# A change to a kernel

A Trainium2 kernel in Tile. Each change is traced through the code before it is run; then its result is given, and at the end why.

## The inputs

From the reference program:

~~~python
D_MODEL = 1024
BATCH = 1
SEQ = 256
DEPTH = 2
D_MIX = D_MODEL
CONV_CH = D_MIX // 2
SGU_CH = D_MIX - CONV_CH
CONV_GROUPS = 8
SGU_HEADS = 4
SGU_HEAD_DIM = SGU_CH // SGU_HEADS
CONV_WIDTH = 31
CHUNK = 128
D_IN = 2 * CONV_CH + 2 * SGU_CH
D_FF = 2816
N_EXPERTS = 8
TOP_K = 2
N_DENSE = (DEPTH + 1) // 2
N_MOE = DEPTH // 2
EPS = 1e-6
kernel_name = "hybrid_conv_gmlp_moe_block"
_drawn_inputs = setup_inputs
def setup_inputs(seed: int = 0) -> dict:
    key = jax.random.key(seed)
    ks = jax.random.split(key, 24)
    nrm = lambda k, shp, s: jax.random.normal(k, shp, jnp.float32) * s
    L = DEPTH
    return {
        "x": nrm(ks[0], (BATCH, SEQ, D_MODEL), 1.0),
        "norm_mix": 1.0 + nrm(ks[1], (L, D_MODEL), 0.05),
        "w_in": nrm(ks[2], (L, D_MODEL, D_IN), D_MODEL ** -0.5),
        "conv_w": nrm(ks[3], (L, CONV_WIDTH, 1, CONV_CH), CONV_WIDTH ** -0.5),
        "conv_b": nrm(ks[4], (L, CONV_CH), 0.02),
        "conv_ng": 1.0 + nrm(ks[5], (L, CONV_CH), 0.05),
        "conv_nb": nrm(ks[6], (L, CONV_CH), 0.02),
        "sgu_ng": 1.0 + nrm(ks[7], (L, SGU_CH), 0.05),
        "sgu_nb": nrm(ks[8], (L, SGU_CH), 0.02),
        "sgu_w": nrm(ks[9], (L, SGU_HEADS, CHUNK, CHUNK), CHUNK ** -0.5),
        "sgu_b": 1.0 + nrm(ks[10], (L, SGU_HEADS, CHUNK), 0.1),
        "w_out": nrm(ks[11], (L, D_MIX, D_MODEL), D_MIX ** -0.5),
        "norm_ffn": 1.0 + nrm(ks[12], (L, D_MODEL), 0.05),
        "ffn_wg": nrm(ks[13], (N_DENSE, D_MODEL, D_FF), D_MODEL ** -0.5),
        "ffn_wu": nrm(ks[14], (N_DENSE, D_MODEL, D_FF), D_MODEL ** -0.5),
        "ffn_wd": nrm(ks[15], (N_DENSE, D_FF, D_MODEL), D_FF ** -0.5),
        "moe_router": nrm(ks[16], (N_MOE, D_MODEL, N_EXPERTS), D_MODEL ** -0.5),
        "moe_wg": nrm(ks[17], (N_MOE, N_EXPERTS, D_MODEL, D_FF), D_MODEL ** -0.5),
        "moe_wu": nrm(ks[18], (N_MOE, N_EXPERTS, D_MODEL, D_FF), D_MODEL ** -0.5),
        "moe_wd": nrm(ks[19], (N_MOE, N_EXPERTS, D_FF, D_MODEL), D_FF ** -0.5),
        "norm_final": 1.0 + nrm(ks[20], (D_MODEL,), 0.05),
    }
def setup_inputs(seed=0):
    import zlib
    import numpy as np
    out = dict(_drawn_inputs(seed))
    spreads = {}
    factors = {'conv_nb': 3.632, 'sgu_nb': 3.929}
    for name, (base, spread) in spreads.items():
        noise = np.random.default_rng([zlib.crc32(name.encode()), seed]).standard_normal(out[name].shape)
        drawn = base * np.exp(spread * noise) if base else spread * noise
        out[name] = __import__('jax').numpy.asarray(drawn.astype(out[name].dtype))
    for name, factor in factors.items():
        out[name] = (out[name] * factor).astype(out[name].dtype)
    return out
~~~

## The kernel

This version passes the check below. Parts that the changes do not touch are left out, as marked.

~~~python
from contextlib import ExitStack
import concourse.bass as bass
import concourse.tile as tile
from concourse import mybir
from concourse._compat import with_exitstack
F32 = mybir.dt.float32
F32R = mybir.dt.float32r
I32 = mybir.dt.int32
AF = mybir.ActivationFunctionType
OP = mybir.AluOpType
AX = mybir.AxisListType
PSUM = bass.MemoryType.PSUM
P = 128
S = 256
NT = 2
D = 1024
KD = D // P
# ... lines 18 to 22 left out
KF = FF // P
E = 8
EPS = 1e-6
CHUNKS = [(0, 512), (512, 512), (1024, 512), (1536, 512), (2048, 512), (2560, 256)]
# ... lines 27 to 39 left out
):
    nc = tc.nc
    V = nc.vector
    A = nc.scalar
    G = nc.gpsimd
    T = nc.tensor
    consts = ctx.enter_context(tc.tile_pool(name="consts", bufs=1))
    rawp = ctx.enter_context(tc.tile_pool(name="raw", bufs=RAW_BUFS))
    splitp = ctx.enter_context(tc.tile_pool(name="split", bufs=SPLIT_BUFS))
    mmp = ctx.enter_context(tc.tile_pool(name="mm", bufs=6, space=PSUM))
    trp = ctx.enter_context(tc.tile_pool(name="tr", bufs=2, space=PSUM))
    xs = consts.tile([P, NT, D], F32, name="xs")
    xv = x[0].rearrange("(t p) d -> p t d", p=P)
    for t in range(NT):
        nc.sync.dma_start(xs[:, t], xv[:, t])
    def mm_tile(name):
        return mmp.tile([P, 512], F32, name=name, tag="mm")
    def tr_tile(name="ptr"):
        return trp.tile([P, 512], F32, name=name, tag="tr")
    units = []
    def col_units(w, c0, n, native=()):
        wv = w.rearrange("(k p) f -> p k f", p=P)
        per = 2048 // n
        ids = []
        for k0 in range(0, KD, per):
            for h in ((2,) if k0 // per in native else (0, 1)):
                ids.append(len(units))
                units.append((wv[:, k0:k0 + per, c0:c0 + n], h, n))
        return ids
    def row_units(w, k0, k1, native=False):
        wv = w.rearrange("(k p) f -> p k f", p=P)
        ids = []
        for k in range(k0, k1, 2):
            for h in ((2,) if native else (0, 1)):
                ids.append(len(units))
                units.append((wv[:, k:k + 2, :], h, D))
        return ids
    plan = {}
    for l in range(2):
        for hf in range(2):
            plan[l, "gate", hf] = col_units(w_in[l], 512 + hf * 256, 256, NATIVE[f"gate{hf}"])
            plan[l, "a", hf] = col_units(w_in[l], hf * 256, 256, NATIVE[f"a{hf}"])
        for nm, c0 in (("v", 1536), ("u", 1024)):
            plan[l, nm] = col_units(w_in[l], c0, 512, NATIVE[nm])
        plan[l, "og"] = row_units(w_out[l], 4, 8, True)
        plan[l, "oc"] = row_units(w_out[l], 0, 4, True)
        if l == 0:
            for ci, (c0, n) in enumerate(CHUNKS):
                plan["fg", ci] = col_units(ffn_wg[0], c0, n)
                plan["fu", ci] = col_units(ffn_wu[0], c0, n)
            plan["fd"] = row_units(ffn_wd[0], 0, KF)
    for e in range(E):
        for ci, (c0, n) in enumerate(CHUNKS):
            plan["mg", e, ci] = col_units(moe_wg[0, e], c0, n)
            plan["mu", e, ci] = col_units(moe_wu[0, e], c0, n)
        plan["md", e] = row_units(moe_wd[0, e], 0, KF)
    st = dict(next=0, raw=None)
    ready = {}
    def unit_next():
        i = st["next"]
        st["next"] += 1
        ap, h, n = units[i]
        if h != 1:
            st["raw"] = rawp.tile([P, 2048], F32, name="wraw")
            nc.sync.dma_start(st["raw"].rearrange("p (k f) -> p k f", f=n), ap)
        if h == 2:
            ready[i] = (st["raw"], None)
            return
        src = st["raw"][:, h * 1024:(h + 1) * 1024]
        hi = splitp.tile([P, 1024], F32R, name="whi")
        lo = splitp.tile([P, 1024], F32R, name="wlo")
        A.activation(hi, src, AF.Copy)
        V.tensor_sub(lo, src, hi.bitcast(F32))
        ready[i] = (hi, lo)
    def unit(i):
        while st["next"] <= min(i + AHEAD, len(units) - 1):
            unit_next()
        return ready.pop(i)
    bg = []
    def pump(n):
        for _ in range(min(n, len(bg))):
            bg.pop(0)()
    def passes(bank, n, w, lo, xs_, c, t, first, last):
        sl = slice(t * P, (t + 1) * P)
        if lo is None:
            T.matmul(bank, xs_[2][:, c, sl], w, start=first, stop=last)
        else:
            T.matmul(bank, xs_[0][:, c, sl], w, start=first, stop=False)
            T.matmul(bank, xs_[0][:, c, sl], lo, start=False, stop=False)
            T.matmul(bank, xs_[1][:, c, sl], w, start=False, stop=last)
    def proj(ids, n, xs_, banks, pumps=0):
        k = 0
        for i in ids:
            hi, lo = unit(i)
            for q in range((2048 if lo is None else 1024) // n):
                for t, b in enumerate(banks):
                    ws = slice(q * n, (q + 1) * n)
                    passes(b[:, :n], n, hi[:, ws], None if lo is None else lo[:, ws], xs_, k, t, k == 0, k == KD - 1)
                k += 1
            pump(pumps)
    def down(ids, k0, as_, banks, first, last, pumps=0):
        k = k0
        for j, i in enumerate(ids):
            hi, lo = unit(i)
            nq = 2 if lo is None else 1
# ... lines 145 to 160 stand in the diff
    G.memset(ident, 0.0)
    G.affine_select(out=ident, in_=ident, compare_op=OP.not_equal, fill=1.0, base=0,
                    pattern=[[-1, P]], channel_multiplier=1)
    trim = consts.tile([P, P], F32, name="trim")
    G.memset(trim, 1.0)
    G.affine_select(out=trim, in_=trim, compare_op=OP.is_ge, fill=0.0, base=0,
                    pattern=[[1, P]], channel_multiplier=-1)
    ones = consts.tile([P, P], F32, name="ones")
    G.memset(ones, 1.0)
    blk = consts.tile([P, P], F32, name="blk")
    G.memset(blk, 0.0)
    G.memset(blk[0:64, 0:64], 1.0 / 64)
    G.memset(blk[64:128, 64:128], 1.0 / 64)
    cen = consts.tile([P, P], F32, name="cen")
    V.tensor_sub(cen, ident, blk)
    setup = tc.alloc_tile_pool(name="setup", bufs=1)
    rows = setup.tile([64, P], F32, name="rows")
    nc.scalar.dma_start(rows[0:16], norm_mix.rearrange("l (k p) -> (l k) p", p=P))
    nc.scalar.dma_start(rows[16:32], norm_ffn.rearrange("l (k p) -> (l k) p", p=P))
    nc.scalar.dma_start(rows[32:40], conv_b.rearrange("l (k p) -> (l k) p", p=P))
    nc.scalar.dma_start(rows[40:48], conv_ng.rearrange("l (k p) -> (l k) p", p=P))
    nc.scalar.dma_start(rows[48:56], conv_nb.rearrange("l (k p) -> (l k) p", p=P))
    nc.scalar.dma_start(rows[56:64], sgu_b.rearrange("l h t -> (l h) t"))
    crow = setup.tile([W * NC4, 2, P], F32, name="crow")
    nc.scalar.dma_start(crow, conv_w.rearrange("l w o (k p) -> (w o k) l p", p=P))
    vt = consts.tile([P, 64], F32, name="vt")
    cwt = consts.tile([P, 2, W * NC4], F32, name="cwt")
    ps = tr_tile()
    T.transpose(ps[:, :64], rows, ident[:64, :64])
    for l in range(2):
        T.transpose(ps[:, 64 + 128 * l:64 + 128 * l + W * NC4], crow[:, l], ident[:W * NC4, :W * NC4])
    A.activation(vt, ps[:, :64], AF.Copy)
    for l in range(2):
        A.activation(cwt[:, l], ps[:, 64 + 128 * l:64 + 128 * l + W * NC4], AF.Copy)
    setup.release()
    gfin = consts.tile([P, D], F32, name="gfin")
    nc.scalar.dma_start(gfin, bass.AP(tensor=norm_final.tensor, offset=norm_final.offset, ap=[[0, P], [1, D]]))
    smallp = ctx.enter_context(tc.tile_pool(name="small", bufs=2))
    def rsqrt(o, v, n):
        t = smallp.tile([P, 16], I32, name="rs_t")
        y = smallp.tile([P, 16], F32, name="rs_y")
        z = smallp.tile([P, 16], F32, name="rs_z")
        t, y, z = t[:, :n], y[:, :n], z[:, :n]
        V.tensor_scalar(t, v.bitcast(I32), 1, None, op0=OP.logical_shift_right)
        V.tensor_scalar(y.bitcast(I32), t, -1.0, float(0x5F3759DF), op0=OP.mult, op1=OP.add)
        for i in range(3):
            V.tensor_tensor(z, y, y, op=OP.mult)
            V.scalar_tensor_tensor(z, z, -0.5, v, op0=OP.mult, op1=OP.mult)
            V.scalar_tensor_tensor(o if i == 2 else y, z, 1.5, y, op0=OP.add, op1=OP.mult)
    def rms(pool):
        sq = pool.tile([P, D], F32, name="sq_scr", tag="scr")
        ms = smallp.tile([P, NT], F32, name="ms")
        va = smallp.tile([P, NT], F32, name="rms_v")
        r = smallp.tile([P, NT], F32, name="rstd")
        for t in range(NT):
            A.activation(sq, xs[:, t], AF.Square, accum_out=ms[:, t:t + 1])
        V.tensor_scalar(va, ms, 1.0 / D, EPS, op0=OP.mult, op1=OP.add)
        rsqrt(r, va, NT)
        return r
    def transpose_pair(src, k2):
        ps = tr_tile()
        for q in range(2):
            for t in range(NT):
                T.transpose(ps[:, q * S + t * P:q * S + (t + 1) * P], src[:, t, (2 * k2 + q) * P:(2 * k2 + q + 1) * P], ident)
        return ps
    def x_transposed(pool, g0, full):
        xh = pool.tile([P, KD, S], F32R, name="xh")
        xl = pool.tile([P, KD, S], F32R, name="xl")
        xf = pool.tile([P, KD, S], F32, name="xf") if full else None
        for k2 in range(KD // 2):
            ps = transpose_pair(xs, k2)
            for q in range(2):
                k = k2 * 2 + q
                g = vt[:, g0 + k:g0 + k + 1]
                src = ps[:, q * S:(q + 1) * S]
                A.activation(xh[:, k], src, AF.Copy, scale=g)
                V.scalar_tensor_tensor(xl[:, k], src, g, xh[:, k].bitcast(F32), op0=OP.mult, op1=OP.subtract)
                if full:
                    A.activation(xf[:, k], src, AF.Copy, scale=g)
        return xh, xl, xf
    def split_ps(h, l, ps):
        A.activation(h, ps, AF.Copy)
        V.tensor_sub(l, ps, h.bitcast(F32))
    def mixer(l):
        with ExitStack() as c2:
            pool = c2.enter_context(tc.tile_pool(name=f"mix{l}", bufs=1))
            xt = x_transposed(pool, 8 * l, True)
            r = rms(pool)
# ... lines 249 to 252 left out
            for i, g in enumerate((sgu_ng, sgu_nb)):
                nc.scalar.dma_start(sgb[:, i], bass.AP(tensor=g.tensor, offset=g.offset + l * C, ap=[[0, P], [1, C]]))
            cpad = pool.tile([P, NC4, PAD + S], F32, name="cpad")
            G.memset(cpad[:, :, :PAD], 0.0)
# ... lines 257 to 260 left out
            acc = pool.tile([P, NC4, S], F32, name="acc")
            xc = pool.tile([P, NC4, S], F32, name="xc")
            sqc = pool.tile([P, NC4, S], F32, name="sqc", tag="scr")
            y = pool.tile([P, KD, S], F32, name="y")
            def taps(cc, w):
                on_act = w > 0 and w <= ACT_TAPS
                def f():
                    col = w * NC4 + cc
                    if on_act:
                        pr = pool.tile([P, 2, S], F32, name="pr", bufs=2)
                        for q in range(2):
                            A.activation(pr[:, q], cpad[:, cc + q, w:w + S], AF.Copy, scale=cwt[:, l, col + q:col + q + 1])
                        V.tensor_tensor(acc[:, cc:cc + 2], acc[:, cc:cc + 2], pr, op=OP.add)
                        return
                    for q in range(2):
                        c = cc + q
                        wv = cwt[:, l, col + q:col + q + 1]
                        src = cpad[:, c, w:w + S]
                        if w == 0:
                            V.tensor_scalar(acc[:, c], src, wv, vt[:, 32 + 4 * l + c:33 + 4 * l + c], op0=OP.mult, op1=OP.add)
                        else:
                            V.scalar_tensor_tensor(acc[:, c], src, wv, acc[:, c], op0=OP.mult, op1=OP.add)
                return f
            def conv_norm(c0, m):
                def f():
                    n = 4 * m
                    for c in range(c0, c0 + m):
                        ps = tr_tile("pcen")
                        T.matmul(ps[:, :S], cen, acc[:, c], start=True, stop=True)
                        A.activation(sqc[:, c], ps[:, :S], AF.Square)
                        A.activation(xc[:, c], ps[:, :S], AF.Copy)
                    ps = tr_tile("pvar")
                    for q in range(m):
                        for t in range(NT):
                            o = q * 4 + t * 2
                            T.matmul(ps[:, o:o + 2], sqc[:, c0 + q, t * P:(t + 1) * P], blk[:, 0:128:64], start=True, stop=True)
                    va = smallp.tile([P, 8], F32, name="cvar")
                    rs = smallp.tile([P, 8], F32, name="crs")
                    V.tensor_scalar(va[:, :n], ps[:, :n], EPS, None, op0=OP.add)
                    rsqrt(rs[:, :n], va[:, :n], n)
                    rb = smallp.tile([P, 8, 64], F32, name="crb", bufs=1)
                    A.activation(rb[:, :n], rs[:, :n, None].to_broadcast([P, n, 64]), AF.Copy)
                    ps = tr_tile("prb")
                    for q in range(m):
                        for t in range(NT):
                            o = q * 4 + t * 2
                            T.transpose(ps[:, q * S + t * P:q * S + (t + 1) * P], rb[:, o:o + 2], ident)
                    V.tensor_tensor(xc[:, c0:c0 + m], xc[:, c0:c0 + m], ps[:, :m * S].rearrange("p (c s) -> p c s", c=m), op=OP.mult)
                    for c in range(c0, c0 + m):
                        i = 4 * l + c
                        A.activation(y[:, c], xc[:, c], AF.Silu, scale=vt[:, 40 + i:41 + i], bias=vt[:, 48 + i:49 + i])
                return f
            for hf in range(2):
                cs = slice(hf * 256, (hf + 1) * 256)
                bk = [mm_tile("zg") for _ in range(NT)]
                proj(plan[l, "gate", hf], 256, xt, bk, pumps=PUMPS["g1"])
                for t in range(NT):
                    A.activation(sig[:, t, cs], bk[t][:, :256], AF.Sigmoid, scale=r[:, t:t + 1])
                bk = [mm_tile("za") for _ in range(NT)]
                proj(plan[l, "a", hf], 256, xt, bk, pumps=PUMPS["a1"])
                for t in range(NT):
                    V.scalar_tensor_tensor(cg[:, t, cs], bk[t][:, :256], r[:, t:t + 1], sig[:, t, cs], op0=OP.mult, op1=OP.mult)
                ps = transpose_pair(cg, hf)
                A.activation(cpad[:, 2 * hf:2 * hf + 2, PAD:], ps.rearrange("p (c s) -> p c s", c=2), AF.Copy)
                bg.extend(taps(2 * hf, w) for w in range(W))
                bg.append(conv_norm(2 * hf, 2))
            bk = [mm_tile("zv") for _ in range(NT)]
            proj(plan[l, "v"], 512, xt, bk, pumps=PUMPS["v"])
            for t in range(NT):
                A.activation(v[:, t], bk[t], AF.Gelu, scale=r[:, t:t + 1])
            ps = tr_tile()
            for h in range(4):
                T.transpose(ps[:, h * P:(h + 1) * P], swr[:, h], ident)
            V.tensor_tensor(wst, ps.rearrange("p (h t) -> p h t", h=4),
                            trim[:, None, :].to_broadcast([P, 4, P]), op=OP.mult)
            st6 = smallp.tile([P, 8, 6], F32, name="st6")
            mv = smallp.tile([P, 8, 2], F32, name="mv")
            for i in range(8):
                t, h = divmod(i, 4)
                V.bn_stats(st6[:, i], v[:, t, h * P:(h + 1) * P])
                V.bn_aggr(mv[:, i], st6[:, i])
            va = smallp.tile([P, 8], F32, name="vva")
            rv = smallp.tile([P, 8], F32, name="rv")
            nb = smallp.tile([P, 8], F32, name="nb")
            V.tensor_scalar(va, mv[:, :, 1], EPS, None, op0=OP.add)
            rsqrt(rv, va, 8)
            V.scalar_tensor_tensor(nb, mv[:, :, 0], -1.0, rv, op0=OP.mult, op1=OP.mult)
            for i in range(8):
                t, h = divmod(i, 4)
                A.activation(v[:, t, h * P:(h + 1) * P], v[:, t, h * P:(h + 1) * P], AF.Identity,
                             scale=rv[:, i:i + 1], bias=nb[:, i:i + 1])
            for i in range(2):
                V.tensor_tensor(v, v, sgb[:, i, None, :].to_broadcast([P, NT, C]), op=(OP.mult, OP.add)[i])
            bk = [mm_tile("zu") for _ in range(NT)]
            proj(plan[l, "u"], 512, xt, bk, pumps=PUMPS["u"])
            for t in range(NT):
                A.activation(u[:, t], bk[t], AF.Gelu, scale=r[:, t:t + 1])
            for t in range(NT):
                sp = mm_tile("sp")
                for h in range(4):
                    T.matmul(sp[:, h * P:(h + 1) * P], wst[:, h], v[:, t, h * P:(h + 1) * P], start=True, stop=True)
                for h in range(4):
                    sl = slice(h * P, (h + 1) * P)
                    V.scalar_tensor_tensor(u[:, t, sl], sp[:, sl], vt[:, 56 + 4 * l + h:57 + 4 * l + h], u[:, t, sl],
                                           op0=OP.add, op1=OP.mult)
            for c2_ in range(2):
                ps = transpose_pair(u, c2_)
                A.activation(y[:, 4 + c2_ * 2:6 + c2_ * 2], ps.rearrange("p (c s) -> p c s", c=2), AF.Copy)
            bk = [[mm_tile("wo") for _ in range(2)] for _ in range(NT)]
            down(plan[l, "og"], 4, (None, None, y), bk, True, False, pumps=PUMPS["og"])
            pump(len(bg))
            down(plan[l, "oc"], 0, (None, None, y), bk, False, True)
            for h in range(2):
                for t in range(NT):
# ... lines 375 to 381 stand in the diff
        else:
            A.activation(sg[:, :n], pg[:, :n], AF.Silu, scale=g_scale)
            V.scalar_tensor_tensor(sg[:, :n], pu[:, :n], g_scale, sg[:, :n], op0=OP.mult, op1=OP.mult)
        return sg
    def dense():
        with ExitStack() as c2:
            pool = c2.enter_context(tc.tile_pool(name="ffn", bufs=1))
            xt = x_transposed(pool, 16, False)
            r = rms(pool)
            ah = pool.tile([P, KF, S], F32R, name="ah")
            al = pool.tile([P, KF, S], F32R, name="al")
            def transposes(ci, sgs):
                c0, n = CHUNKS[ci]
                for j2 in range(n // 256):
                    ps = tr_tile()
                    for q in range(2):
                        for t in range(NT):
                            o = j2 * 256 + q * P
                            T.transpose(ps[:, q * S + t * P:q * S + (t + 1) * P], sgs[t][:, o:o + P], ident)
                    k = c0 // P + j2 * 2
                    split_ps(ah[:, k:k + 2], al[:, k:k + 2], ps.rearrange("p (c s) -> p c s", c=2))
            pend = None
            for ci, (c0, n) in enumerate(CHUNKS):
                pg = [mm_tile("pg") for _ in range(NT)]
                proj(plan["fg", ci], n, xt, pg)
                if pend is not None:
                    transposes(*pend)
                pu = [mm_tile("pu") for _ in range(NT)]
                proj(plan["fu", ci], n, xt, pu)
                pend = (ci, [act_unit(pool, n, pg[t], pu[t], r[:, t:t + 1], "sg") for t in range(NT)])
            bk = [[mm_tile("pd") for _ in range(2)] for _ in range(NT)]
            ids = plan["fd"]
            down(ids[:4], 0, (ah, al), bk, True, False)
            transposes(*pend)
            down(ids[4:], 4, (ah, al), bk, False, True)
            for h in range(2):
                for t in range(NT):
                    sl = slice(h * 512, (h + 1) * 512)
                    V.tensor_tensor(xs[:, t, sl], xs[:, t, sl], bk[t][h], op=OP.add)
    def moe():
        with ExitStack() as c2:
# ... lines 423 to 429 stand in the diff
            cint = pool.tile([P, 1], I32, name="cint")
            pool = tc.alloc_tile_pool(name="route", bufs=1)
            gffn = pool.tile([P, D], F32, name="gffn")
# ... lines 433 to 439 stand in the diff
                            pattern=[[1, E], [-1, E]], channel_multiplier=0)
            trs = pool.tile([P, P], F32, name="trs")
# ... lines 442 to 495 stand in the diff
            V.tensor_reduce(l12[:, 0], sc, axis=AX.X, op=OP.add)
            V.tensor_tensor(sc, lg, top2, op=OP.mult)
# ... lines 498 to 503 stand in the diff
            V.tensor_scalar(g12[:, 1], dl, -0.5, 0.5, op0=OP.mult, op1=OP.add)
            for t in range(NT):
                V.tensor_scalar(gate[:, t], top1[:, t], g12[:, 0, t:t + 1], None, op0=OP.mult)
                V.scalar_tensor_tensor(gate[:, t], top2[:, t], g12[:, 1, t:t + 1], gate[:, t], op0=OP.mult, op1=OP.add)
            pc = tr_tile("pcnt")
            for t in range(NT):
                T.matmul(pc[:, 0:E], ones, sel[:, t], start=(t == 0), stop=(t == NT - 1))
            cmax = pool.tile([P, 1], F32, name="cmax")
            V.tensor_reduce(cmax, pc[:, :E], axis=AX.X, op=OP.max)
# ... lines 513 to 536 stand in the diff
            al = pool.tile([P, KF, P], F32R, name="mal")
            def transposes(ci, sg):
                c0, n = CHUNKS[ci]
                m = n // P
                ps = tr_tile()
                for q in range(m):
# ... lines 543 to 590 stand in the diff
                ready.clear()
                st.update(next=0)
                ex = []
                for e in range(E):
# ... lines 595 to 626 stand in the diff
def kernel(**inputs):
    import numpy as _np
    import concourse.bacc as _bacc
    from concourse.bass_utils import run_bass_kernel_spmd as _run
    nc = _bacc.Bacc("TRN2", target_bir_lowering=False, num_devices=1)
    arrays, args = {}, []
    for name in _INS:
        a = _np.ascontiguousarray(inputs[name])
        arrays[f"in_{name}_dram"] = a
        args.append(nc.dram_tensor(f"in_{name}_dram", a.shape, mybir.dt.from_np(a.dtype), kind="ExternalInput").ap())
    for i, (shape, dtype) in enumerate(_OUTS):
        args.append(nc.dram_tensor(f"out_{i}_dram", shape, mybir.dt.from_np(_np.dtype(dtype)), kind="ExternalOutput").ap())
    with tile.TileContext(nc) as tc:
        hybrid_trunk(tc, *args)
    r = _run(nc, [arrays], core_ids=[0])
    return r.results[0]["out_0_dram"]
~~~

## The check

Each version is built for the chip and then run in the instruction-level simulator with its race detector on. The run must end, and the outputs must be finite and agree with the reference within bounds. A version can fail by a data race, a semaphore race, a deadlock, NaN or inf, wrong values, a read of memory that it has not written, or a refusal by the build. The simulator fills memory that was never written with NaN and refuses most reads of bytes that still belong to an earlier tile. Tile gives a tile its slot at its first write; tiles of one tag take their slots in the order in which the code first writes them, while other ready work may be reordered; a deadlock over slots is found when the kernel is built. The race detector takes semaphore waits and drains, with what follows from them, as order. Queue order serves between TensorE's matmuls and transposes, except in the row-tile case below; on another engine it does not order a compute instruction's write after an earlier compute instruction's read, whatever the distance. It also counts as data races, when nothing orders them, two engines on one PSUM bank and 32-partition quadrant, reads included; two matmuls from different row tiles of one tiling mode into one bank and quadrant; and two Pool instructions in which different Q7 cores both read or both write the same 16 partitions, the cores being counted from each operand's start partition. A wait on an engine's compute instruction covers its earlier compute instructions. Most reads of SBUF or PSUM bytes last written under another tensor's name are refused, padding included.

## Change 1, to the kernel above

~~~diff
--- before.py
+++ after.py
@@ -145,16 +145,17 @@
             for q in range(nq):
                 f = first and j == 0 and q == 0
                 z = last and j == len(ids) - 1 and q == nq - 1
-                for t in range(len(banks)):
-                    sl = slice(t * P, (t + 1) * P)
-                    if lo is None:
-                        seq = ((hi, as_[2][:, k, sl]),)
-                    else:
-                        seq = ((hi, as_[0][:, k, sl]), (lo, as_[0][:, k, sl]), (hi, as_[1][:, k, sl]))
-                    for pi, (w, s) in enumerate(seq):
-                        for h in range(2):
-                            o = q * D + h * 512
-                            T.matmul(banks[t][h], s, w[:, o:o + 512], start=(f and pi == 0), stop=(z and pi == len(seq) - 1))
+                for hs in (((0,), (1,)) if z else ((0, 1),)):
+                    for t in range(len(banks)):
+                        sl = slice(t * P, (t + 1) * P)
+                        if lo is None:
+                            seq = ((hi, as_[2][:, k, sl]),)
+                        else:
+                            seq = ((hi, as_[0][:, k, sl]), (lo, as_[0][:, k, sl]), (hi, as_[1][:, k, sl]))
+                        for pi, (w, s) in enumerate(seq):
+                            for h in hs:
+                                o = q * D + h * 512
+                                T.matmul(banks[t][h], s, w[:, o:o + 512], start=(f and pi == 0), stop=(z and pi == len(seq) - 1))
                 k += 1
             pump(pumps)
     ident = consts.tile([P, P], F32, name="ident")
@@ -375,7 +376,7 @@
                     sl = slice(h * 512, (h + 1) * 512)
                     V.tensor_tensor(xs[:, t, sl], xs[:, t, sl], bk[t][h], op=OP.add)
     def act_unit(pool, n, pg, pu, g_scale, name):
-        sg = pool.tile([P, 512], F32, name=name, bufs=4)
+        sg = pool.tile([P, 512], F32, name=name, tag="msg", bufs=4)
         if g_scale is None:
             A.activation(sg[:, :n], pg[:, :n], AF.Silu)
             V.tensor_tensor(sg[:, :n], sg[:, :n], pu[:, :n], op=OP.mult)
@@ -423,7 +424,7 @@
             pool = c2.enter_context(tc.tile_pool(name="moe", bufs=1))
             hh = pool.tile([P, NT, D], F32R, name="hh")
             hl = pool.tile([P, NT, D], F32R, name="hl")
-            oh = pool.tile([P, E, NT, P], F32R, name="oh")
+            oh = pool.tile([P, NT, E, P], F32R, name="oh")
             pos = pool.tile([P, NT, E], F32, name="pos")
             gate = pool.tile([P, NT, E], F32, name="gate")
             iot = pool.tile([P, P], F32, name="iot")
@@ -433,7 +434,7 @@
             nc.scalar.dma_start(gffn, bass.AP(tensor=norm_ffn.tensor, offset=norm_ffn.offset + D, ap=[[0, P], [1, D]]))
             rw = pool.tile([P, KD, E], F32, name="rw")
             nc.scalar.dma_start(rw, moe_router[0].rearrange("(k p) e -> p k e", p=P))
-            G.iota(iot, pattern=[[1, P]], base=0, channel_multiplier=0, allow_small_or_imprecise_dtypes=True)
+            G.iota(iot, pattern=[[1, P]], base=-1024, channel_multiplier=0, allow_small_or_imprecise_dtypes=True)
             tri8 = pool.tile([P, E, E], F32, name="tri8")
             G.memset(tri8, 1.0)
             G.affine_select(out=tri8, in_=tri8, compare_op=OP.is_gt, fill=0.0, base=0,
@@ -442,54 +443,60 @@
             G.memset(trs, 1.0)
             G.affine_select(out=trs, in_=trs, compare_op=OP.is_gt, fill=0.0, base=0,
                             pattern=[[1, P]], channel_multiplier=-1)
-            r = rms(pool)
-            h = pool.tile([P, NT, D], F32, name="h")
-            for t in range(NT):
-                V.scalar_tensor_tensor(h[:, t], xs[:, t], r[:, t:t + 1], gffn, op0=OP.mult, op1=OP.mult)
-                A.activation(hh[:, t], h[:, t], AF.Copy)
             ht = pool.tile([P, KD, S], F32, name="ht")
             for k2 in range(KD // 2):
-                ps = tr_tile()
+                ps = transpose_pair(xs, k2)
                 for q in range(2):
                     k = k2 * 2 + q
-                    for t in range(NT):
-                        T.transpose(ps[:, q * S + t * P:q * S + (t + 1) * P], h[:, t, k * P:(k + 1) * P], ident)
-                A.activation(ht[:, k2 * 2:k2 * 2 + 2], ps.rearrange("p (c s) -> p c s", c=2), AF.Copy)
+                    g = vt[:, 24 + k:25 + k]
+                    if k2 < 2:
+                        A.activation(ht[:, k], ps[:, q * S:(q + 1) * S], AF.Copy, scale=g)
+                    else:
+                        V.tensor_scalar(ht[:, k], ps[:, q * S:(q + 1) * S], g, None, op0=OP.mult)
             pl = tr_tile("plog")
             for t in range(NT):
                 for k in range(KD):
                     T.matmul(pl[:, t * E:(t + 1) * E], ht[:, k, t * P:(t + 1) * P], rw[:, k], start=(k == 0), stop=(k == KD - 1))
             lg = pool.tile([P, NT, E], F32, name="lg")
             V.tensor_copy(lg, pl[:, :NT * E].rearrange("p (t e) -> p t e", t=NT))
-            for t in range(NT):
-                V.tensor_sub(hl[:, t], h[:, t], hh[:, t].bitcast(F32))
+            xg_ = pool.tile([P, NT, D], F32, name="xg_")
+            r = rms(pool)
             gt = pool.tile([P, NT, E, E], F32, name="gt")
             eq = pool.tile([P, NT, E, E], F32, name="eq")
             rank = pool.tile([P, NT, E], F32, name="rank")
-            for t in range(NT):
-                other = lg[:, t, None, :].to_broadcast([P, E, E])
-                mine = lg[:, t, :, None].to_broadcast([P, E, E])
-                V.tensor_tensor(gt[:, t], other, mine, op=OP.is_gt)
-                V.tensor_tensor(eq[:, t], other, mine, op=OP.is_equal)
-                V.tensor_tensor(eq[:, t], eq[:, t], tri8, op=OP.mult)
+            other = lg[:, :, None, :].to_broadcast([P, NT, E, E])
+            mine = lg[:, :, :, None].to_broadcast([P, NT, E, E])
+            V.tensor_tensor(gt, other, mine, op=OP.is_gt)
+            V.tensor_tensor(eq, other, mine, op=OP.is_equal)
+            V.tensor_tensor(eq, eq, tri8[:, None].to_broadcast([P, NT, E, E]), op=OP.mult)
             V.tensor_tensor(gt, gt, eq, op=OP.add)
             V.tensor_reduce(rank, gt, axis=AX.X, op=OP.add)
             top1 = pool.tile([P, NT, E], F32, name="top1")
             top2 = pool.tile([P, NT, E], F32, name="top2")
             sel = pool.tile([P, NT, E], F32, name="sel")
             V.tensor_scalar(sel, rank, 2.0, None, op0=OP.is_lt)
-            V.tensor_scalar(top1, rank, 1.0, None, op0=OP.is_lt)
-            V.tensor_sub(top2, sel, top1)
             pp = tr_tile("ppos")
             T.matmul(pp[:, 0:E], trs, sel[:, 0], start=True, stop=True)
             T.matmul(pp[:, E:2 * E], ones, sel[:, 0], start=True, stop=False)
             T.matmul(pp[:, E:2 * E], trs, sel[:, 1], start=False, stop=True)
-            V.tensor_scalar(pos, sel, -1024.0, 1024.0, op0=OP.mult, op1=OP.add)
-            V.tensor_tensor(pos, pos, pp[:, :2 * E].rearrange("p (t e) -> p t e", t=NT), op=OP.add)
-            def one_hot(e, dst):
-                for t in range(NT):
-                    V.tensor_scalar(dst[:, t], iot, pos[:, t, e:e + 1], None, op0=OP.is_equal)
-            one_hot(0, oh[:, 0])
+            V.scalar_tensor_tensor(pos, sel, -1024.0, pp[:, :2 * E].rearrange("p (t e) -> p t e", t=NT), op0=OP.mult, op1=OP.add)
+            def one_hot(e0):
+                for t in range(NT):
+                    V.tensor_tensor(oh[:, t, e0:e0 + 2], iot[:, None, :].to_broadcast([P, 2, P]),
+                                    pos[:, t, e0:e0 + 2, None].to_broadcast([P, 2, P]), op=OP.is_equal)
+            one_hot(0)
+            for hf in range(2):
+                cs = slice(hf * 512, (hf + 1) * 512)
+                for t in range(NT):
+                    V.tensor_tensor(xg_[:, t, cs], xs[:, t, cs], gffn[:, cs], op=OP.mult)
+            for hf in range(2):
+                cs = slice(hf * 512, (hf + 1) * 512)
+                for t in range(NT):
+                    A.activation(hh[:, t, cs], xg_[:, t, cs], AF.Copy, scale=r[:, t:t + 1])
+                    V.scalar_tensor_tensor(hl[:, t, cs], xg_[:, t, cs], r[:, t:t + 1], hh[:, t, cs].bitcast(F32),
+                                           op0=OP.mult, op1=OP.subtract)
+            V.tensor_scalar(top1, rank, 1.0, None, op0=OP.is_lt)
+            V.tensor_sub(top2, sel, top1)
             sc = pool.tile([P, NT, E], F32, name="sc")
             l12 = pool.tile([P, 2, NT], F32, name="l12")
             V.tensor_tensor(sc, lg, top1, op=OP.mult)
@@ -498,6 +505,7 @@
             V.tensor_reduce(l12[:, 1], sc, axis=AX.X, op=OP.add)
             dl = pool.tile([P, NT], F32, name="dl")
             V.tensor_sub(dl, l12[:, 0], l12[:, 1])
+            V.tensor_tensor(dl, dl, r, op=OP.mult)
             A.activation(dl, dl, AF.Tanh, scale=0.5)
             g12 = pool.tile([P, 2, NT], F32, name="g12")
             V.tensor_scalar(g12[:, 0], dl, 0.5, 0.5, op0=OP.mult, op1=OP.add)
@@ -513,24 +521,25 @@
             V.tensor_copy(cint, cmax)
             pool.release()
             pool = c2.enter_context(tc.tile_pool(name="experts", bufs=1))
-            def gather(ohe):
-                xh = pool.tile([P, KD, P], F32R, name="xgh", bufs=2)
-                xl = pool.tile([P, KD, P], F32R, name="xgl", bufs=2)
-                for src, dst in ((hh, xh), (hl, xl)):
-                    for k4 in range(2):
+            def gather(e0):
+                xh = pool.tile([P, KD, 2 * P], F32R, name="xgh")
+                xl = pool.tile([P, KD, 2 * P], F32R, name="xgl")
+                for k2 in range(KD // 2):
+                    for src, dst in ((hh, xh), (hl, xl)):
                         ps = tr_tile("pgat")
-                        for q in range(4):
-                            k = k4 * 4 + q
+                        for q in range(2):
+                            k = k2 * 2 + q
                             for t in range(NT):
-                                T.matmul(ps[:, q * P:(q + 1) * P], src[:, t, k * P:(k + 1) * P], ohe[:, t],
+                                T.matmul(ps[:, q * 256:(q + 1) * 256], src[:, t, k * P:(k + 1) * P],
+                                         oh[:, t, e0:e0 + 2].rearrange("p e s -> p (e s)"),
                                          start=(t == 0), stop=(t == NT - 1))
-                        A.activation(dst[:, k4 * 4:k4 * 4 + 4], ps.rearrange("p (k s) -> p k s", k=4), AF.Copy)
+                        A.activation(dst[:, k2 * 2:k2 * 2 + 2], ps.rearrange("p (k s) -> p k s", k=2), AF.Copy)
                 return xh, xl
-            def back(ohe):
+            def back(e):
                 pt = pool.tile([P, NT, P], F32R, name="pt", bufs=2)
                 ps = tr_tile("ppt")
                 for t in range(NT):
-                    T.transpose(ps[:, t * P:(t + 1) * P], ohe[:, t].bitcast(F32), ident)
+                    T.transpose(ps[:, t * P:(t + 1) * P], oh[:, t, e].bitcast(F32), ident)
                 A.activation(pt, ps[:, :S].rearrange("p (t s) -> p t s", t=NT), AF.Copy)
                 return pt
             ah = pool.tile([P, KF, P], F32R, name="mah")
@@ -543,48 +552,20 @@
                     T.transpose(ps[:, q * P:(q + 1) * P], sg[:, q * P:(q + 1) * P], ident)
                 k = c0 // P
                 split_ps(ah[:, k:k + m], al[:, k:k + m], ps[:, :n].rearrange("p (c s) -> p c s", c=m))
-            def combine(e, pd, pt):
+            def combine(e, pd, pt, after=None):
                 oh_ = pool.tile([P, 2, 512], F32R, name="eoh")
                 ol_ = pool.tile([P, 2, 512], F32R, name="eol")
                 for h2 in range(2):
                     split_ps(oh_[:, h2], ol_[:, h2], pd[h2])
-                for h2 in range(2):
-                    for t in range(NT):
+                for t in range(NT):
+                    for h2 in range(2):
                         ps = tr_tile("pcomb")
                         T.matmul(ps, pt[:, t], oh_[:, h2], start=True, stop=False)
                         T.matmul(ps, pt[:, t], ol_[:, h2], start=False, stop=True)
                         sl = slice(h2 * 512, (h2 + 1) * 512)
                         V.scalar_tensor_tensor(xs[:, t, sl], ps, gate[:, t, e:e + 1], xs[:, t, sl], op0=OP.mult, op1=OP.add)
-            xg = gather(oh[:, 0])
-            prev = None
-            for e in range(E):
-                xh, xl = xg
-                pend = None
-                for ci, (c0, n) in enumerate(CHUNKS):
-                    pg = mm_tile("mpg")
-                    proj(plan["mg", e, ci], n, (xh, xl), [pg])
-                    if pend is not None:
-                        transposes(*pend)
-                    if ci == 0:
-                        pt = back(oh[:, e])
-                        if prev is not None:
-                            combine(*prev)
-                            prev = None
-                    pu = mm_tile("mpu")
-                    proj(plan["mu", e, ci], n, (xh, xl), [pu])
-                    pend = (ci, act_unit(pool, n, pg, pu, None, "msg"))
-                    if ci == 2 and e + 1 < E:
-                        one_hot(e + 1, oh[:, e + 1])
-                pd = [mm_tile("mpd") for _ in range(2)]
-                ids = plan["md", e]
-                down(ids[:4], 0, (ah, al), [pd], True, False)
-                transposes(*pend)
-                down(ids[4:16], 4, (ah, al), [pd], False, False)
-                if e + 1 < E:
-                    xg = gather(oh[:, e + 1])
-                down(ids[16:], 16, (ah, al), [pd], False, True)
-                prev = (e, pd, pt)
-            combine(*prev)
+                    if after is not None:
+                        after(t)
             def second_half():
                 V.tensor_scalar(pos, pos, -128.0, None, op0=OP.add)
                 units.clear()
@@ -595,32 +576,75 @@
                     g = [(col_units(moe_wg[0, e], c0, n), col_units(moe_wu[0, e], c0, n)) for c0, n in CHUNKS]
                     ex.append((g, row_units(moe_wd[0, e], 0, KF)))
                 for e in range(E):
-                    one_hot(e, oh[:, e])
-                    xh, xl = gather(oh[:, e])
-                    pt = back(oh[:, e])
+                    if e % 2 == 0:
+                        one_hot(e)
+                        xg2 = gather(e)
+                    pt = back(e)
                     for ci, (c0, n) in enumerate(CHUNKS):
                         pg = mm_tile("mpg")
-                        proj(ex[e][0][ci][0], n, (xh, xl), [pg])
+                        proj(ex[e][0][ci][0], n, slots(xg2, e), [pg])
                         pu = mm_tile("mpu")
-                        proj(ex[e][0][ci][1], n, (xh, xl), [pu])
+                        proj(ex[e][0][ci][1], n, slots(xg2, e), [pu])
                         transposes(ci, act_unit(pool, n, pg, pu, None, "msg"))
                     pd = [mm_tile("mpd") for _ in range(2)]
                     down(ex[e][1], 0, (ah, al), [pd], True, True)
                     combine(e, pd, pt)
+            def slots(xg, e):
+                o = (e % 2) * P
+                return tuple(v[:, :, o:o + P] for v in xg)
+            xg = gather(0)
+            prev = None
+            for e in range(E):
+                xt = slots(xg, e)
+                pend = None
+                for ci, (c0, n) in enumerate(CHUNKS):
+                    pg = mm_tile("mpg")
+                    proj(plan["mg", e, ci], n, xt, [pg])
+                    if pend is not None:
+                        transposes(*pend)
+                    if ci == 0:
+                        pt = back(e)
+                        if prev is not None:
+                            combine(*prev)
+                            prev = None
+                    pu = mm_tile("mpu")
+                    proj(plan["mu", e, ci], n, xt, [pu])
+                    pend = (ci, act_unit(pool, n, pg, pu, None, "msg"))
+                    if ci == 2 and e % 2 and e + 1 < E:
+                        one_hot(e + 1)
+                pd = [mm_tile("mpd") for _ in range(2)]
+                ids = plan["md", e]
+                down(ids[:4], 0, (ah, al), [pd], True, False)
+                transposes(*pend)
+                down(ids[4:16], 4, (ah, al), [pd], False, False)
+                if e % 2 and e + 1 < E:
+                    xg = gather(e + 1)
+                down(ids[16:], 16, (ah, al), [pd], False, True)
+                prev = (e, pd, pt)
             cnt = nc.values_load(cint[0:1, 0:1], min_val=0, max_val=S)
             with tc.If(cnt > P):
                 second_half()
+            ov = out[0].rearrange("(t p) d -> p t d", p=P)
+            def finish(t):
+                ms = smallp.tile([P, 2], F32, name="fms")
+                va = smallp.tile([P, 2], F32, name="fva")
+                rf = smallp.tile([P, 1], F32, name="frs")
+                for h2 in range(2):
+                    sl = slice(h2 * 512, (h2 + 1) * 512)
+                    sq = pool.tile([P, 512], F32, name="fsq", tag="msg", bufs=4)
+                    A.activation(sq, xs[:, t, sl], AF.Square, accum_out=ms[:, h2:h2 + 1])
+                V.tensor_scalar(va[:, 0:1], ms[:, 0:1], 1.0 / D, EPS, op0=OP.mult, op1=OP.add)
+                V.scalar_tensor_tensor(va[:, 1:2], ms[:, 1:2], 1.0 / D, va[:, 0:1], op0=OP.mult, op1=OP.add)
+                rsqrt(rf, va[:, 1:2], 1)
+                for h2 in range(2):
+                    sl = slice(h2 * 512, (h2 + 1) * 512)
+                    V.scalar_tensor_tensor(xs[:, t, sl], xs[:, t, sl], rf, gfin[:, sl], op0=OP.mult, op1=OP.mult)
+                    nc.sync.dma_start(ov[:, t, sl], xs[:, t, sl])
+            combine(*prev, after=finish)
     mixer(0)
     dense()
     mixer(1)
     moe()
-    with tc.tile_pool(name="fin", bufs=1) as pool:
-        r = rms(pool)
-        y = pool.tile([P, NT, D], F32, name="y")
-        ov = out[0].rearrange("(t p) d -> p t d", p=P)
-        for t in range(NT):
-            V.scalar_tensor_tensor(y[:, t], xs[:, t], r[:, t:t + 1], gfin, op0=OP.mult, op1=OP.mult)
-            nc.sync.dma_start(ov[:, t], y[:, t])
 _INS = ["x", "norm_mix", "w_in", "conv_w", "conv_b", "conv_ng", "conv_nb", "sgu_ng", "sgu_nb", "sgu_w", "sgu_b",
         "w_out", "norm_ffn", "ffn_wg", "ffn_wu", "ffn_wd", "moe_router", "moe_wg", "moe_wu", "moe_wd", "norm_final"]
 _OUTS = [((1, S, D), "float32")]
~~~

### Trace

1. The diff, hunk by hunk.
 - `down`: on the last row block only, the loop over banks runs once for h=0, then once for h=1.
 - `act_unit`: `sg` gets tag `msg`, bufs=4, in pools `ffn` and `experts`.
 - `oh`: shape [P, E, NT, P] becomes [P, NT, E, P].
 - `iot`: base becomes -1024.
 - Router: raw `xs` is transposed and scaled by `vt`. `h` goes and `xg_` comes. Ranking uses batched 4-D operands. `pos` has a new formula and `one_hot` handles two experts. `hh`/`hl` are made later, and `dl` is multiplied by `r`.
 - `gather`: handles two experts, with 256 columns per PSUM group and `xgh`/`xgl` single-buffered.
 - `back`, `combine`: new `oh` index, t outside h2, and an `after` hook.
 - `second_half`, main loop: work in pairs through `slots`.
 - Tail: the last `combine` moves behind `tc.If`, `finish` normalises in place in `xs` and stores, and pool `fin` is gone.

2. `down`. With z false, `hs` is (0,1), the old order. With z true, the q=last block issues, for h=0, t=0 with its 1 or 3 passes and then t=1, and afterwards the same for h=1. Each `banks[t][h]` is its own [P,512] fp32 tile, 2048 bytes, one bank. Does any bank lose or repeat a pass? In the dense call, 2 h × 2 t × 3 passes = 12, as before. `start` needs `f and pi == 0`. In the one-call case over 22 blocks, f and z fall on different blocks. `k += 1` remains once per q. Sums are complete, and a DVE read of bank h=0 during matmuls into h=1 touches another bank.

3. Router values. `rows[16:32]` holds norm_ffn as (l k), so layer 1 block k is column 24+k, matching `vt[:, 24 + k:25 + k]`. `transpose_pair(xs, k2)` puts q at columns q*256, and `ps[:, q * S:(q + 1) * S]` reads exactly those. For k2=0,1 ACT writes `ht`; for 2,3 DVE does. All 8 blocks are written before the `pl` matmuls. Is leaving out `r` wrong? It is positive and constant over a token's experts, so ranks are unchanged apart from rounding. The softmax difference needs it, and `V.tensor_tensor(dl, dl, r, op=OP.mult)` restores it before Tanh, with both operands [P,2]. `r` is from `smallp`, and its `rstd` tag gets no further tile in `moe`.

4. Batched ranking. `other` has free steps (8,0,1), `mine` (8,1,0), and the output (64,8,1): three free dimensions. The Trainium skill (DVE scalar operands) describes the tensor-tensor layout as three 3-D patterns, and the SBUF page carries the partition count apart from the element steps. So three free dimensions fit. `tri8[:, None]` is (0,8,1), also three. `gt`, `eq` and `rank` are each fully written before they are read.

5. Positions. A selected token gets pos = -1024 + count before it. Slot s of `iot` is -1024+s, so the match is s=count. An unselected token gets pos between 0 and 256, while `iot` stays in -1024..-897: no match. After `V.tensor_scalar(pos, pos, -128.0, ...)`, count 128 gives -1024, slot 0. Count 127 gives -1025, no match, and unselected values are at least -128. All are integers exact in fp32. The `pos` instruction has one SBUF tensor, `sel`, and one PSUM tensor, `pp`, which is legal.

6. `hh` and `hl`. `xg_` is filled for all four (t, half) parts before the ACT/DVE pairs read it. hh = round(xg_*r) and hl = xg_*r - hh, equal to the old split apart from ordinary rounding. The bytes of `h` (8192) are replaced by those of `xg_` (8192).

7. One-hot pairs. `one_hot(0)` fills experts 0,1. At e=1, ci=2 it fills 2,3; at e=3, 4,5; at e=5, 6,7; at e=7 `e + 1 < E` stops it. `gather(e + 1)` runs at the end of the same odd e. `back(e)` reads `oh[:, t, e]` later still. No slice is read before its write.

8. `gather`. `oh[:, t, e0:e0+2]` is contiguous, 2×128=256 columns. `ps` columns are q*256, so two groups fill one bank. Group q=0 finishes t=0,1 before q=1 starts. The Trainium skill (PSUM) says a first-flag matmul clears bits over the bank, not data, so the finished sums stay. The copy takes [P,2,256] into `dst[:, k2 * 2:k2 * 2 + 2]`, 4 trips for 8 blocks. Could the single buffer cycle? The last readers of the old pair are the `mu` projections at ci=5 of the odd e, all issued before `gather(e + 1)`. `down` reads only `ah`/`al`, so the slot can be released. For expert 7, `slots` gives columns 128..255, matching the second half of the pair.

9. `prev` across the If. `pd` of expert 7 holds 2 of the 6 mm slots, and one of the two `pt` slots is held. Can `second_half` starve? It needs one `pg`, one `pu` and two `pd` at once: 4, and 2+4=6. Its `pt` for e=0 takes the free slot, released by its own `combine` before e=1 writes one. Slots come from a free pool and not a fixed rotation, so the held ones need not be waited for. `eoh`, `eol` and tr slots are not held by `prev`. `oh` being rewritten does no harm, since `pt` was already copied. The contributions to `xs` commute, and `gate` is not altered.

10. `finish`. `if after is not None` stands in the t loop after both h2 trips, so `xs[:, t]` is complete, `second_half` included. `ms` columns 0 and 1 are written by `accum_out`. Then va0 = ms0/D + EPS and va1 = ms1/D + va0, so EPS enters once. `rsqrt` with n=1 takes `va[:, 1:2]` and writes `rf`. Does the in-place scaling touch later work? t=1 uses only `xs[:, 1]`. Each DMA follows its own DVE write of the same tile, a dependency that Tile records. `pool` here is `experts`, still open; `fsq` is 2048 bytes in the existing `msg` slots.

11. Space. `xgh`+`xgl` were 2×2×4096 and are 2×8192: equal. `msg` is 4×2048 as before. New are `fms`, `fva` and `frs`, 6×32=192 bytes. The growth is small, and the raw and split buffer counts are among the left-out lines, so no total is formed.

12. Forecast. No fault was met. The riskiest new access is `combine(*prev, after=finish)` reading `pd` and `pt` after the If. It is closed by the 2+4 count against `bufs=6` and by `pt` with bufs=2 drawn from a free pool. The remaining doubts are the live PSUM tiles across the branch and the 192 bytes.

Verdict before the run: it passes the check (chance of passing: 84 in 100).

### Result

The version deadlocked.

~~~text
DeadlockException: Deadlock detected!
Tile pt_10254 (needed by I-10200, BassTileConditionalBlock from kernel.py::625) is waiting for a slot of tag 'pt' (without tag= or offset=, a tile's tag is its name) of pool 'experts' (bufs=2); only 1 of that tag's slots is held (by pt_9398), but this control-flow block can't start until as many are free as its body uses.
If the tiles on a line above must be live at the same time, raise bufs= for their tag or give some of them another tag.
  line 663, in kernel: with tile.TileContext(nc) as tc:
~~~

## Trying a fix

The message says that `pt_10254`, needed by the conditional block, waits for tag `pt` of pool `experts` with bufs=2. One slot is held, by `pt_9398`, and the block starts only once as many are free as its body uses. Here 2 - 1 = 1 is free. `pt_9398` is the `pt` of expert 7, kept in `prev` because the change moved the last combine behind `with tc.If(cnt > P):` as `combine(*prev, after=finish)`. Its release comes after the block that waits for it. The same move keeps both `mpd` tiles in 2 of the 6 `mm` slots, leaving 4, while the body writes many tiles of that tag. A repair can leave nothing in `prev` across the branch. Raising bufs for `pt` would leave the PSUM tiles held, and `mm` plus `tr` already take all eight banks. So the combine goes before the If, and `finish` alone follows it.

~~~diff
--- before.py
+++ after.py
@@ -622,4 +622,5 @@
                 down(ids[16:], 16, (ah, al), [pd], False, True)
                 prev = (e, pd, pt)
+            combine(*prev)
             cnt = nc.values_load(cint[0:1, 0:1], min_val=0, max_val=S)
             with tc.If(cnt > P):
@@ -641,5 +642,6 @@
                     V.scalar_tensor_tensor(xs[:, t, sl], xs[:, t, sl], rf, gfin[:, sl], op0=OP.mult, op1=OP.mult)
                     nc.sync.dma_start(ov[:, t, sl], xs[:, t, sl])
-            combine(*prev, after=finish)
+            for t in range(NT):
+                finish(t)
     mixer(0)
     dense()
~~~

The combine of expert 7 now ends the use of `pt`, `mpd`, `eoh` and `eol` before the block, so their slots can all be released. `finish` still reads `xs` after both expert halves, and normalises and stores in place. The patch adds no tile and no space. The remaining risk is a second fault that the deadlock hid, in the batched router operands, the paired gather or the 192 new bytes of small tiles; the trace found none, so it weighs little. Chance of passing: 88 in 100.

The patched version passed the check.

The run confirms that with the last combine ahead of the branch the build ends and the check passes, though the patched version was not run on a chip. The patch cures the fault. It does not show whether the `mm` tiles alone would have blocked, and more slots for `pt` were not tried. So it is not shown that a repair has to leave nothing in `prev`. It gives up the hook that finishes `xs[:, 0]` between the two halves of the last combine; the parameter `after` stays in `combine`, unused.

## Why change 1 failed

The deciding rule comes from the message: a conditional block starts only when as many slots of a tag are free as its whole body uses. The body calls `back(e)` for eight experts, so it uses both slots of `pt`. Before the change `combine(*prev)` stood ahead of `nc.values_load`, and no `pt` or `mm` tile with a reader behind the block was held when the block began.

On a chip. The build stops while the instructions are being ordered, so no program exists and nothing reaches a chip.

The trace in hindsight. Step 9 found the place but applied the wrong rule: "Its `pt` for e=0 takes the free slot, released by its own `combine` before e=1 writes one." It assumed, unchecked, that the body takes slots one at a time as straight-line code does. An If body is scheduled as one discrete unit, and the slots it uses have to be free at entry. So its conclusion "so the held ones need not be waited for" is false as well: a free pool helps only when enough of its slots are free at entry. The printed code showed two `pt` slots, eight `back(e)` calls in the body and one tile held across it by a reader behind it.

The sum 2+4=6 for `mm` used the same wrong measure, peak live tiles. It also counted `pg` and `pu` as live beside both `pd` tiles, although in the code's order `act_unit` has read them before `pd` is written. No message named `mm`, and that tag was not tested alone.

Step 12 named this access as the riskiest and closed it with those counts. The checks on `down`, positions, one-hot pairs and `gather` concern code that the patched version keeps and that passed with it. Step 10 holds for the body of `finish`, which is kept too, but its hook in `combine` is no longer used.

To carry over. When a change moves the last reader of a pooled tile behind a `tc.If`, compare the tag's free slots at entry with the slots that the whole body uses, not with its peak of live tiles. A tile held across the block, not used in its body and released only after it closes a cycle if the body uses more slots of that tag than are free beside it.
